# A change to a kernel

A Trainium2 kernel in raw Bass. Each change is traced through the code before it is run; then its result is given, and at the end why.

## The inputs

From the reference program:

~~~python
D_MODEL = 1024
BATCH = 1
SEQ = 128
DEPTH = 2
DEC_BATCH = 1
DEC_SEQ = 1024
PAST_LEN = 128
GRID_W = 64
N_MIXERS = 2
N_HYENA = (DEPTH + 1) // 2
N_SSD = DEPTH // 2
RMS_EPS = 1e-6
HY_SHORT_W = 3
HY_EMB = 33
HY_BANDS = (HY_EMB - 1) // 2
HY_HIDDEN = 64
HY_SHORT_DECAY_FRAC = 0.3
HY_LONG_DECAY_FRAC = 1.5
HY_DECAY_TARGET = 1e-2
HY_MAX_DECAY = math.log(HY_DECAY_TARGET) / HY_SHORT_DECAY_FRAC
HY_MIN_DECAY = math.log(HY_DECAY_TARGET) / HY_LONG_DECAY_FRAC
SSD_D_INNER = 2 * D_MODEL
SSD_HEAD_DIM = 64
SSD_HEADS = SSD_D_INNER // SSD_HEAD_DIM
SSD_GROUPS = 4
SSD_STATE = 128
SSD_CONV_W = 5
SSD_CHUNK = 128
SSD_XBC = SSD_D_INNER + 2 * SSD_GROUPS * SSD_STATE
SSD_IN = SSD_D_INNER + SSD_XBC + 2 * SSD_HEADS
N_EXPERTS = 16
EXPERT_FF = 1024
EC_FACTOR = 2
kernel_name = 'hybrid_hyena_ssd_expert_choice_dit_step'
~~~

The reference program's inputs, by name, type and shape:

~~~text
x_prompt: float32 [1, 128, 1024]
x_sample: float32 [1, 1024, 1024]
state_ssd: float32 [1, 1, 2, 32, 64, 128]
c: float32 [1, 1024]
c_ctx: float32 [1024]
norm_g: float32 [2, 2, 1024]
ada_w: float32 [2, 1024, 6144]
ada_b: float32 [2, 6144]
hy_in_w: float32 [1, 1024, 3072]
hy_in_b: float32 [1, 3072]
hy_short_w: float32 [1, 3, 3072]
hy_short_b: float32 [1, 3072]
hy_f_w1: float32 [1, 33, 64]
hy_f_b1: float32 [1, 64]
hy_f_w2: float32 [1, 64, 64]
hy_f_b2: float32 [1, 64]
hy_f_w3: float32 [1, 64, 2048]
hy_f_freq: float32 [1, 64]
hy_f_bias: float32 [1, 1024]
hy_out_w: float32 [1, 1024, 1024]
ssd_in_w: float32 [1, 1024, 5184]
ssd_conv_w: float32 [1, 5, 3072]
ssd_conv_b: float32 [1, 3072]
ssd_dt_bias: float32 [1, 2, 32]
ssd_A_log: float32 [1, 2, 32]
ssd_D: float32 [1, 32]
ssd_norm_g: float32 [1, 2048]
ssd_out_w: float32 [1, 2048, 1024]
moe_router: float32 [2, 1024, 16]
moe_w_gate: float32 [2, 16, 1024, 1024]
moe_w_up: float32 [2, 16, 1024, 1024]
moe_w_down: float32 [2, 16, 1024, 1024]
final_norm_g: float32 [1024]
~~~

## The kernel

This version passes the check below. Parts that the changes do not touch are left out, as marked.

~~~python
from contextlib import ExitStack
import numpy as np
import concourse.bass as bass
from concourse import mybir
F32 = mybir.dt.float32
F32R = mybir.dt.float32r
U32 = mybir.dt.uint32
ALU = mybir.AluOpType
ACT = mybir.ActivationFunctionType
AX = mybir.AxisListType
P = 128
D = 1024
KD = D // P
TILES = 9
# ... lines 15 to 19 left out
HALF = 512
HY_HID = 64
HY_EMB = 33
NFFT = 2 * LAT
HEADS = 32
# ... lines 25 to 28 left out
Z_TILES = 16
# ... lines 30 to 47 left out
    def __init__(self, eng, sem, base=0):
        self.eng, self.sem, self.base, self.n = eng, sem, base, 0
    def step(self, ins):
        ins.then_inc(self.sem, 1)
        self.n += 1
        return self.base + self.n
    def link(self, ins):
        self.eng.wait_ge(self.sem, self.step(ins))
class Mem:
# ... lines 57 to 62 left out
    def sb(self, name, shape, dt=F32):
        return self.ctx.enter_context(self.nc.sbuf_tensor(self.prefix + name, shape, dt))
    def psum(self, name="banks"):
        return self.ctx.enter_context(self.nc.psum_tensor(self.prefix + name, [P, 8, HALF], F32))
    def sem(self, name):
        sem = self.nc.alloc_semaphore(name=self.prefix + name)
        self.sems.append(sem)
        return sem
# ... lines 71 to 77 left out
        self.keep, self.ring, self.rows, self.s_in, self.s_acc = keep, ring, rows, s_in, s_acc
        self.ada = io["ada_w"].rearrange("l (u k p) n -> p l u k n", p=P, u=ADA_SLOTS)
    def load(self, sp, n):
        layer, at = n // 12, n % 12 * HALF
# ... lines 82 to 98 left out
def phase_front(nc, io, keep):
    mod = keep["modulation"]
    rows = mod.rows
    with ExitStack() as ctx:
# ... lines 103 to 114 left out
        pb = m.psum()
# ... lines 116 to 138 left out
        s_hi = m.sem("leading_ready")
# ... lines 140 to 143 left out
        def src(t):
# ... lines 145 to 170 left out
            def _(pool):
                for n, name in enumerate(("hy_f_b1", "hy_f_b2", "hy_f_freq")):
                    for half in range(2):
                        pool.dma_start(stage[F_ROW + n:F_ROW + n + 1, 3, half * HY_HID:(half + 1) * HY_HID], io[name]
                                       ).then_inc(s_stage, 16)
                for n, (source, at, cnt) in enumerate(keep["param_rows"]):
                    pool.dma_start(stage[at[1]:at[1] + cnt, at[0], :], source).then_inc(s_stage, 16)
                pool.dma_start(d_all[:, :], io["ssd_D"].partition_broadcast(P)).then_inc(s_d, 16)
# ... lines 179 to 339 left out
        pb = m.psum()
# ... lines 341 to 348 left out
        s_hi = m.sem("leading_ready")
# ... lines 350 to 356 left out
            def _(sp):
                for t in range(TILES):
                    b = t % RING
                    if t >= RING:
                        sp.wait_ge(s_xn, t - RING + 1)
                    sp.dma_start(xr[:, b, :], x_rows[t]).then_inc(s_x[b], 16)
                ssd_first(sp, io, keep)
# ... lines 364 to 397 left out
            def _(pe):
                for t in range(TILES):
                    pe.wait_ge(s_xn, t + 1)
                    if t >= 2:
                        pe.wait_ge(s_ea, 4 * (t - 1))
                        pe.wait_ge(s_ed, 4 * (t - 1))
                    for k in range(KD):
                        ins = pe.transpose(pb[:, 2 * (t % 2) + k // 4, (k % 4) * P:(k % 4 + 1) * P],
                                           xn[:, t % 2, k * P:(k + 1) * P], keep["ident"][:, :])
                    ins.then_inc(s_tr, 1)
# ... lines 408 to 438 left out
def hyena_weights(sp, io, keep, q):
    win = io["hy_in_w"][0].rearrange("(k p) (s j c) -> p k s j c", p=P, s=3, c=P)
    sp.dma_start(keep["hy_w"][:, q % 3, :, :], win[:, :, HY_PARTS[q % 3], q // 3, :]).then_inc(keep["s_hy_w"][q % 3], 16)
def phase_hyena_in(nc, io, keep):
    mod = keep["modulation"]
    rows = mod.rows
    with ExitStack() as ctx:
# ... lines 446 to 454 left out
        pb = m.psum()
# ... lines 456 to 463 left out
        s_u = m.sem("u_ready")
# ... lines 465 to 486 left out
        with nc.Block() as block:
# ... lines 488 to 514 left out
            def _(pe):
# ... lines 516 to 527 left out
                def turn(blk, gos):
                    b = blk % 2
                    pe.wait_ge(s_u, blk + 1)
# ... lines 531 to 549 left out
            def _(act):
# ... lines 551 to 569 left out
                def lead(q):
# ... lines 571 to 574 left out
                    act.activation(split[:, q % 2, 0, :, :], w[:, q % 3, :, :], ACT.Copy).then_inc(s_hi, 1)
                def evict_u(blk, gos):
                    b = blk % 2
                    for go in gos:
# ... lines 579 to 582 left out
                        act.activation(u_rows[:, b, tiles[0]:tiles[1], :],
                                       pb[:, 6 + go % 2, 0:(tiles[1] - tiles[0]) * P].rearrange("p (a c) -> p a c", c=P),
                                       ACT.Copy).then_inc(s_ur, 1)
# ... lines 586 to 598 left out
            def _(dve):
                def rest(q):
                    dve.wait_ge(s_hi, q + 1)
                    dve.tensor_tensor(split[:, q % 2, 1, :, :], w[:, q % 3, :, :],
                                      split[:, q % 2, 0, :, :].bitcast(F32), ALU.subtract).then_inc(s_lo, 1)
# ... lines 604 to 628 left out
                for q in range(HY_TILES):
# ... lines 630 to 638 left out
                    last = prm[:, 2, 48 + part * 8 + blk:49 + part * 8 + blk]
# ... lines 640 to 645 left out
                    if n == 1:
# ... lines 647 to 649 left out
                        dve.tensor_tensor(u[:, blk % 2, :], out[:, 0, :], out[:, 1, :], ALU.mult).then_inc(s_u, 1)
# ... lines 651 to 653 left out
            def _(pool):
                for blk in range(HY_TILES // 3):
                    pool.wait_ge(s_cv, 3 * blk + 3)
                    pool.dma_start(x0_dram[blk], out[:, 2, :]).then_inc(s_x0[blk % 2], 16)
                    pool.wait_ge(s_ur, 3 * (blk + 1))
                    pool.dma_start(u_dram[:, :, blk * P:(blk + 1) * P], u_rows[:, blk % 2, :, :]).then_inc(s_us[blk % 2], 16)
                for b in range(2):
                    pool.wait_ge(s_x0[b], 64)
                    pool.wait_ge(s_us[b], 64)
TAPS = 2 * LAT + 2 * CTX_ROWS
TAP_TILES = TAPS // P
FOLD = TAPS // 2
# ... lines 666 to 669 left out
class Filter:
    PIECES = 3
    WIDTH = FOLD // PIECES
    def __init__(self, m, io, filt, prm):
        self.io, self.filt = io, filt
# ... lines 675 to 688 left out
        io, s_in = self.io, self.s_in
        eng.dma_start(self.z[:, :], io["zfeat"]).then_inc(s_in, 16)
        eng.dma_start(self.w1[:, :], io["hy_f_w1"][0]).then_inc(s_in, 16)
        for half in range(2):
            at = slice(half * HY_HID, (half + 1) * HY_HID)
            eng.dma_start(self.w2[at, :], io["hy_f_w2"][0]).then_inc(s_in, 16)
    def products(self, pe, pb, layer):
# ... lines 696 to 698 left out
        for n in range(self.PIECES):
            for half in range(2):
                at = slice(half * HY_HID, (half + 1) * HY_HID)
                cols = n * self.WIDTH
                if layer:
                    w, src = self.w2[at, :], self.h1[at, cols:cols + self.WIDTH]
                else:
                    w, src = self.w1[:, :], self.z[:, half * FOLD + cols:half * FOLD + cols + self.WIDTH]
# ... lines 707 to 727 left out
SQ = float(np.sqrt(0.5))
RE, IM = 0, 1
BLOCKS = 9
CTX_BLOCK = 8
ORDER = (CTX_BLOCK, 0, 1, 2, 3, 4, 5, 6, 7)
U_ORDER = (CTX_BLOCK, 2, 0, 3, 1, 4, 5, 6, 7)
# ... lines 734 to 739 stand in the diff
def conv_filter_half(sp, io, keep, h):
    at = slice(h * HALF, (h + 1) * HALF)
    delta, w3, fbias = keep["conv_early"][0:3]
    s_half = keep["s_conv_half"]
    sp.dma_start(delta, io["deltas"][:, at].partition_broadcast(P)).then_inc(s_half, 16)
    for back in range(2):
        sp.dma_start(w3[back * HY_HID:(back + 1) * HY_HID, :],
                     io["hy_f_w3"][0][:, back * D + h * HALF:back * D + (h + 1) * HALF]).then_inc(s_half, 16)
    sp.dma_start(fbias, io["hy_f_bias"][:, at]).then_inc(s_half, 16)
def conv_first(sp, io, keep):
# ... lines 750 to 779 stand in the diff
        s_win = m.sem("window_ready")
        s_kp = m.sem("taps_projected")
        s_tap = m.sem("tap_windowed")
        s_dve = m.sem("dve")
        s_zk = m.sem("filter_sums")
        s_kd = m.sem("filter_block")
        s_ke = m.sem("filter_kept")
        s_zu = m.sem("input_sums")
        s_ud = m.sem("input_block")
        s_pr = m.sem("product_ready")
        s_iv = m.sem("inverse_done")
        s_ve = m.sem("inverse_kept")
        s_x0 = [m.sem(f"x0_in{b}") for b in range(2)]
# ... lines 793 to 818 stand in the diff
                    if h:
                        for half in range(2):
                            cols = slice(half * HALF, (half + 1) * HALF)
                            sp.dma_start(keep["hyout_w"][:, :, cols], io["hy_out_w"][0].rearrange("(k p) n -> p k n", p=P)[:, :, cols]
                                         ).then_inc(keep["s_hyout_w"][half], 16)
                    for ct in range(CT_HALF):
                        if ct >= 1 and ct + 1 < CT_HALF:
                            sp.wait_ge(s_g, h * CT_HALF + ct)
                            sp.dma_start(x0[(ct + 1) % 2], io["x0_dram"][h * CT_HALF + (ct + 1)]).then_inc(s_x0[(ct + 1) % 2], 16)
                        sp.wait_ge(s_g, h * CT_HALF + (ct + 1))
                        sp.dma_start(io["g_dram"][h * CT_HALF + ct], gt).then_inc(s_gs, 16)
                sp.wait_ge(s_gs, 16 * 2 * CT_HALF)
            @block.tensor
            def _(pe):
# ... lines 833 to 866 stand in the diff
                    pe.wait_ge(s_ve, h * CT_HALF)
                    for i, pair in enumerate(PAIRS):
                        if i >= 2:
                            pe.wait_ge(s_tap, h * TAP_TILES + 2 * (i - 1))
                        elif i == 1:
                            pe.wait_ge(s_g, h * CT_HALF)
                        origin = pair in WITH_ORIGIN
                        for back in range(2):
                            rows = slice(back * HY_HID, (back + 1) * HY_HID)
                            ins = pe.matmul(pb[:, 4 + 2 * (i % 2) + back, :], filt[rows, pair * P:(pair + 1) * P], w3[rows, :],
                                            start=True, stop=bool(back) or not origin)
# ... lines 878 to 889 stand in the diff
                        if ct >= 2:
                            pe.wait_ge(s_ve, h * CT_HALF + (ct - 1))
                        for g in range(3):
# ... lines 893 to 909 stand in the diff
            def _(act):
                act.wait_ge(s_negt, 16)
                with act.Fori(0, 2) as h:
                    act.wait_ge(s_half, h * 64 + 64)
                    for n in range(TAP_TILES):
                        tt = tap_tile(PAIRS[n // 2], n % 2)
# ... lines 916 to 925 stand in the diff
                            act.wait_ge(s_g, h * CT_HALF + (ct - 1))
                        v = vs[ct % 2]
                        act.activation(v[:, 0:3 * HALF].rearrange("p (a c) -> p a c", c=HALF),
                                       pb[:, 3 * (ct % 2):3 * (ct % 2) + 3, :], ACT.Copy)
                        act.activation(v[:, 3 * HALF:4 * HALF], pb[:, 6, :], ACT.Copy).then_inc(s_ve, 1)
            @block.vector
            def _(dve):
                tt_ = dve.tensor_tensor
                with dve.Fori(0, 2) as h:
                    ch = Chain(dve, s_dve, h * DVE_STEPS)
                    step = ch.step
                    def done():
                        dve.wait_ge(s_dve, ch.base + ch.n)
                    dve.wait_ge(s_iv, h * CT_HALF)
                    def q(n):
                        return taps[:, 2 * n:2 * n + 2, :]
                    def zz(n):
                        return z[:, n, :, :]
                    a, b = tmp[:, 0:2, :], tmp[:, 2:4, :]
                    stt = dve.scalar_tensor_tensor
                    for n in range(TAP_TILES):
                        i, back = n // 2, n % 2
                        dve.wait_ge(s_win, h * TAP_TILES + (n + 1))
                        if back == 0:
                            dve.wait_ge(s_kp, h * BLOCKS + (i + 1))
                        tt_(taps[:, tap_tile(PAIRS[i], back), :], pb[:, 4 + 2 * (i % 2) + back, :], win[:, n % 2, :], ALU.mult
                            ).then_inc(s_tap, 1)
                        if n in (5, 9, 13, 17):
                            k = (n - 5) // 4
                            dve.wait_ge(s_tap, h * TAP_TILES + (n + 1))
                            if k == 0:
                                dve.wait_ge(s_gs, h * 16 * CT_HALF)
                            step(tt_(zz(4 + k), q(k), q(k + 4), ALU.add))
# ... lines 959 to 1001 stand in the diff
                        dve.wait_ge(s_ud, h * BLOCKS + (at + 1))
                        done()
                        dve.wait_ge(s_pr, h * BLOCKS + at)
                        step(tt_(tmp[:, 0, :], pb[:, lo, :], kf(blk)[:, RE, :], ALU.mult))
                        step(tt_(tmp[:, 2, :], pb[:, lo, :], kf(blk)[:, IM, :], ALU.mult))
# ... lines 1007 to 1020 stand in the diff
                        dve.wait_ge(s_ve, h * CT_HALF + (ct + 1))
                        def piece(n, k=1):
# ... lines 1023 to 1025 left out
                        step(tt_(t_(0, 2), piece(2, 2), piece(4, 2), ALU.add))
                        step(tt_(t_(2, 2), piece(2, 2), piece(4, 2), ALU.subtract))
                        step(tt_(t_(4), piece(6), piece(7), ALU.add))
# ... lines 1029 to 1033 left out
                        dve.wait_ge(s_gs, (h * CT_HALF + ct) * 16)
# ... lines 1035 to 1041 left out
                        step(tt_(t_(4), t_(5), piece(1), ALU.add))
                        done()
                        step(dve.scalar_tensor_tensor(y[1], t_(6), SQ, t_(0), ALU.mult, ALU.add))
                        step(dve.scalar_tensor_tensor(y[3], t_(7), -SQ, t_(4), ALU.mult, ALU.add))
                        done()
                        dve.wait_ge(s_x0[ct % 2], h * 32 + (ct // 2 + 1) * 16)
                        step(dve.scalar_tensor_tensor(gt[:, 0:CTX_ROWS], pb[:, 7, 0:P], float(NFFT // (2 * CTX_ROWS)),
                                                      x0[ct % 2][:, 0:CTX_ROWS], ALU.mult, ALU.mult))
# ... lines 1050 to 1055 stand in the diff
        self.turned = pb[:, turn_bank:turn_bank + 2, :]
        self.logit = pb[:, logit_bank, 0:EXPERTS]
        self.aff_t = pb[0:EXPERTS, aff_bank, 0:P]
# ... lines 1059 to 1082 left out
        io, layer = self.io, self.layer
# ... lines 1084 to 1104 left out
    def keep_turned(self, act, t):
# ... lines 1106 to 1108 left out
        act.activation(self.ht[:, :, :].rearrange("p (a k) c -> p a (k c)", a=2), self.turned, ACT.Copy).then_inc(self.s_ht, 1)
# ... lines 1110 to 1162 left out
def phase_hyena_out(nc, io, keep):
    x_rows = io["x_dram"].rearrange("(t p) d -> t p d", p=P)
    with ExitStack() as ctx:
# ... lines 1166 to 1175 left out
        pb = m.psum()
# ... lines 1177 to 1182 left out
        s_hi = m.sem("leading_ready")
# ... lines 1184 to 1197 left out
        with nc.Block() as block:
# ... lines 1199 to 1229 left out
            def _(act):
                def lead(t):
# ... lines 1232 to 1235 left out
                    act.activation(g_parts[:, t % 2, 0, :, :], g[:, t % G_RING, :, :], ACT.Copy).then_inc(s_hi, 1)
                for half in range(2):
                    act.wait_ge(s_w[half], 16)
                    for piece in range(W_PIECES):
                        ks, cols = weight_piece(half, piece)
                        act.activation(w_parts[:, 0, ks, cols], w[:, ks, cols], ACT.Copy).then_inc(s_hi, 1)
# ... lines 1242 to 1255 left out
            def _(pool):
                for t in range(TILES):
                    pool.wait_ge(s_sum, t + 1)
                    pool.dma_start(x_rows[t], xr[:, t % 3, :]).then_inc(s_st[t % 3], 16)
                    router.store(pool, t)
                for b in range(3):
                    pool.wait_ge(s_st[b], 48)
                router.stored(pool)
# ... lines 1264 to 1291 left out
            def _(dve):
# ... lines 1293 to 1299 left out
                def rest(t):
                    dve.wait_ge(s_hi, lead_count(t))
                    dve.tensor_tensor(g_parts[:, t % 2, 1, :, :], g[:, t % G_RING, :, :],
                                      g_parts[:, t % 2, 0, :, :].bitcast(F32), ALU.subtract).then_inc(s_lo, 1)
# ... lines 1304 to 1340 left out
    name, half = (("moe_w_gate", 0), ("moe_w_up", 0), ("moe_w_gate", 1), ("moe_w_up", 1),
                  ("moe_w_down", 0), ("moe_w_down", 1))[j]
# ... lines 1343 to 1346 left out
        self.keep, self.pb = keep, pb
# ... lines 1348 to 1357 left out
        pb, keep, vals, idxf, four = self.pb, self.keep, self.vals, self.idxf, self.four
# ... lines 1359 to 1392 left out
        keep, pb = self.keep, self.pb
# ... lines 1394 to 1406 left out
        pb = m.psum()
# ... lines 1408 to 1411 left out
            def _(sp):
                for j in range(PIECES):
                    sp.dma_start(keep["ring"][:, j, :, :], expert_piece(io, layer, j, 0)).then_inc(keep["s_ring"][j], 16)
            @block.tensor
            def _(pe):
                choice.turn(pe)
            @block.vector
            def _(dve):
                ch = Chain(dve, s_dve)
                choice.choose(dve, ch)
                choice.tables(dve)
# ... lines 1423 to 1438 left out
        pb = m.psum()
# ... lines 1440 to 1474 left out
            def _(pool):
                for t in range(TILES):
                    pool.wait_ge(s_h, t + 1)
                    pool.dma_start(h_rows[t], hr[:, t % 2, :]).then_inc(s_hs[t % 2], 16)
# ... lines 1479 to 1585 left out
def phase_experts(nc, io, keep, layer):
    with ExitStack() as ctx:
# ... lines 1588 to 1600 left out
        pb = m.psum()
# ... lines 1602 to 1620 left out
        with nc.Block() as block:
            @block.sync
            def _(sp):
                sp.dma_start(g2[:, :], io["vec_dram"][layer, LATENT, V_G2:V_G2 + 1, :].partition_broadcast(P)).then_inc(s_g2, 16)
                for j in range(4):
                    sp.dma_start(g2c[32 * j:32 * j + 32, :],
                                 io["vec_dram"][layer, CTX, V_G2:V_G2 + 1, j * QUARTER:(j + 1) * QUARTER].partition_broadcast(32)
                                 ).then_inc(s_g2, 16)
                with sp.Fori(1, EXPERTS) as e:
                    for j in range(PIECES):
                        if j < 4:
                            sp.wait_ge(s_gu, e * 8 - (4 if j < 2 else 0))
                        else:
                            sp.wait_ge(s_dn, e * 3 - 1)
                        sp.dma_start(ring[:, j, :, :], expert_piece(io, layer, j, e)).then_inc(s_ring[j], 16)
# ... lines 1636 to 1707 left out
            def _(act):
# ... lines 1709 to 1716 left out
                def lead(e, half, part):
# ... lines 1718 to 1738 left out
            def _(dve):
                def rest(e, half, part):
                    dve.wait_ge(s_wh, e * 4 + (2 * half + part + 1))
                    ks = slice(4 * part, 4 * part + 4)
                    dve.tensor_tensor(wd[:, half, 1, ks, :], ring[:, 4 + half, ks, :], wd[:, half, 0, ks, :].bitcast(F32),
                                      ALU.subtract).then_inc(s_wl, 1)
# ... lines 1745 to 1784 left out
R_DT, R_DA, R_CUM, R_W, R_TOT = range(5)
# ... lines 1786 to 1813 left out
    at = z_tile_of(q) * P if x is None else INNER + x * P
# ... lines 1815 to 1818 left out
    win = io["ssd_in_w"][0].rearrange("(k p) n -> p k n", p=P)
    sp.dma_start(keep["ssd_w"][:, q % SSD_RING, :, :], win[:, :, tile_columns(q)]).then_inc(keep["s_ssd_w"][q % SSD_RING], 16)
def ssd_first(sp, io, keep):
    win = io["ssd_in_w"][0].rearrange("(k p) n -> p k n", p=P)
# ... lines 1823 to 1829 left out
GH = HEADS // GROUPS
# ... lines 1831 to 1837 left out
def phase_ssd_in(nc, io, keep):
    with ExitStack() as ctx:
# ... lines 1840 to 1853 left out
        pb = m.psum()
# ... lines 1855 to 1881 left out
        prm, rates, tri, ident = keep["prm"], keep["rates"], keep["tri"], keep["ident"]
# ... lines 1883 to 1918 left out
        with nc.Block() as block:
# ... lines 1920 to 2099 left out
            def _(act):
                ch = Chain(act, s_act)
                def lead(q):
# ... lines 2103 to 2135 left out
                def decays(n):
                    u = U_DECAY + n
                    slot, back = ((R_CUM, 0), (R_CUM, 1), (None, 0), (None, 1), (R_TOT, 0), (R_TOT, 1))[n]
# ... lines 2139 to 2237 left out
            def _(dve):
                ch = Chain(dve, s_dve)
                def rest(q):
                    if q >= TILES_IN:
                        return
                    dve.wait_ge(s_hi, q + 1)
                    dve.tensor_tensor(split[:, q % 2, 1, :, :], w[:, q % SSD_RING, :, :], split[:, q % 2, 0, :, :].bitcast(F32),
                                      ALU.subtract).then_inc(s_lo, 1)
                def taps(q):
# ... lines 2247 to 2295 left out
                def add(g, i, d):
                    u, nxt = step_unit(g, i, d), (i + 1) % 2
                    dve.wait_ge(s_unit, u + 1)
                    dve.wait_ge(s_dec, 2 * STEPS * g + 2 * i + d + 1)
                    dve.tensor_tensor(state[:, d, nxt, :], state[:, d, nxt, :], side(u), ALU.add).then_inc(s_side[u % 2], 1)
                def slot(g, s):
# ... lines 2302 to 2361 left out
            def _(pool):
                for q in range(TILES_IN):
# ... lines 2364 to 2368 left out
                    else:
                        pool.wait_ge(s_si, XBC_BEFORE[q] + 1)
                        group, at = (x // 4, x % 4) if x < Z_TILES else (x % 4, 4 + (x - Z_TILES) // 4)
# ... lines 2372 to 2382 left out
def phase_scan(nc, io, keep):
# ... lines 2384 to 2386 left out
    with ExitStack() as ctx:
# ... lines 2388 to 2399 left out
        part = m.sb("part", [P, 2, GW])
# ... lines 2401 to 2404 left out
        tmp = m.sb("tmp", [P, D])
        st = m.sb("stats", [P, 2])
        pb = m.psum()
# ... lines 2408 to 2436 left out
        rates, ident, tri, prm = keep["rates"], keep["ident"], keep["tri"], keep["prm"]
# ... lines 2438 to 2445 left out
        with nc.Block() as block:
            @block.sync
            def _(sp):
                def load(n):
# ... lines 2450 to 2452 left out
                    src = bass.AP(io["row_dram"].tensor, (t * 2 * HEADS + g * GH) * P, [[0, P], [HEADS * P, 2], [1, GH * P]])
# ... lines 2454 to 2582 left out
            def _(dve):
# ... lines 2584 to 2631 left out
                def residual(t):
# ... lines 2633 to 2645 left out
                    dve.tensor_tensor(xr[:, t % 2, :], xr[:, t % 2, :], tmp[:, :], ALU.add).then_inc(s_sum, 1)
# ... lines 2647 to 2689 left out
            def _(sp):
                sp.dma_start(x[:, 0, :], x_rows[0]).then_inc(s_x[0], 16)
                sp.dma_start(g[:, :], io["final_norm_g"].rearrange("(a d) -> a d", a=1).partition_broadcast(P)).then_inc(s_g, 16)
                for t in range(1, TILES):
                    sp.dma_start(x[:, t, :], x_rows[t]).then_inc(s_x[t], 16)
                for t in range(TILES):
                    sp.wait_ge(s_y, t + 1)
                    dst = io["y_prompt"][0] if t == 0 else io["y_sample"][0, (t - 1) * P:t * P, :]
                    sp.dma_start(dst, x[:, t, :]).then_inc(s_out, 16)
                sp.wait_ge(s_out, 16 * TILES)
            @block.scalar
            def _(act):
                for t in range(TILES):
                    act.wait_ge(s_x[t], 16)
                    act.activation(squares[:, t, :], x[:, t, :], ACT.Square, accum_out=st[:, t, 0:1]).then_inc(s_sq, 1)
                    act.wait_ge(s_sq, t + 1)
                    act.activation(st[:, t, 1:2], st[:, t, 0:1], ACT.Sqrt, bias=keep["eps"][:, 0:1], scale=1.0 / D
                                   ).then_inc(s_root, 1)
            @block.vector
            def _(dve):
                dve.wait_ge(s_g, 16)
                for t in range(TILES):
                    dve.wait_ge(s_root, t + 1)
                    dve.reciprocal(st[:, t, 2:3], st[:, t, 1:2]).then_inc(s_rcp, 1)
                    dve.wait_ge(s_rcp, t + 1)
                    dve.scalar_tensor_tensor(x[:, t, :], x[:, t, :], st[:, t, 2:3], g[:, :], ALU.mult, ALU.mult
                                             ).then_inc(s_y, 1)
def build(nc, io):
    with ExitStack() as ctx:
        m = Mem(nc, ctx)
        tri = m.sb("tri", [P, 5, P])
        keep = {
# ... lines 2722 to 2729 left out
            "s_const": ctx.enter_context(nc.semaphore("const_in")),
# ... lines 2731 to 2740 left out
        with nc.Block() as block:
            @block.sync
            def _(sp):
# ... lines 2744 to 2749 stand in the diff
        until_conv = ctx.enter_context(ExitStack())
        early = Mem(nc, until_conv, "early_")
        keep["filt"] = early.sb("filt", [P, FOLD])
        keep["negt"] = early.sb("negt", [P, TAP_TILES])
        ring = early.sb("ring", [P, ADA_SLOTS, ADA_K, HALF])
# ... lines 2755 to 2772 left out
        with ExitStack() as ssd:
            keep["rates"] = ssd.enter_context(nc.sbuf_tensor("rates", [P, TILES, 5, 2 * HEADS], F32))
# ... lines 2775 to 2788 left out
def shape_constants():
# ... lines 2790 to 2798 left out
        at = np.concatenate([np.arange(n), n - np.arange(n)])
        at[n] = 0
# ... lines 2801 to 2807 left out
    zfeat = np.concatenate([z1[:, :LAT], z2[:, :CTX_ROWS], z1[:, LAT:], z2[:, CTX_ROWS:]], 1)
    negt = -np.concatenate([t1, t2]).reshape(18, P).T
    negt[0, [8, 17]] = -1e4
    deltas = np.abs(np.linspace(np.log(1e-2) / 1.5, np.log(1e-2) / 0.3, D, dtype=np.float32))[None]
    b = np.arange(256)
    ang = lambda k, r_: 2 * np.pi * ((b[:, None] * (8 * k[None] + r_)) % NFFT) / NFFT
    k1, k2 = np.arange(128), np.arange(256)
    f0 = np.concatenate([np.cos(ang(k1, 0)), -np.sin(ang(k1, 0))], 1)
# ... lines 2816 to 2822 stand in the diff
    g4 = np.concatenate([np.cos(ang(k1, 4)), -np.sin(ang(k1, 4))], 1).T * 2
    inv04 = np.stack([g0, g4]).reshape(2, 2, P, 256).transpose(2, 0, 1, 3) / NFFT
    inv = []
    for r_ in (2, 1, 3):
        c, s = np.cos(ang(k2, r_)).T, np.sin(ang(k2, r_)).T
        inv.append(np.concatenate([np.concatenate([c, s], 1), np.concatenate([-s, c], 1)], 0).reshape(4, P, 512))
    inv = np.stack(inv).transpose(2, 0, 1, 3) * 2 / NFFT
# ... lines 2830 to 2845 left out
    io = {n[3:]: nc.dram_tensor(n, a.shape, F32, kind="ExternalInput").ap() for n, a in arrays.items()}
# ... lines 2847 to 2853 left out
    arrays, io = lay_out(nc, inputs)
# ... lines 2855 to 2857 left out
~~~

## The check

Each version is built for the chip and then run in the instruction-level simulator with its race detector on. The run must end, and the outputs must be finite and agree with the reference within bounds. A version can fail by a data race, a semaphore race, a deadlock, NaN or inf, wrong values, a read of memory that it has not written, or a refusal by the build. The simulator fills memory that was never written with NaN and refuses most reads of bytes that still belong to an earlier tile. The race detector takes semaphore waits and drains, with what follows from them, as order. Queue order serves between TensorE's matmuls and transposes, except in the row-tile case below; on another engine it does not order a compute instruction's write after an earlier compute instruction's read, whatever the distance. It also counts as data races, when nothing orders them, two engines on one PSUM bank and 32-partition quadrant, reads included; two matmuls from different row tiles of one tiling mode into one bank and quadrant; and two Pool instructions in which different Q7 cores both read or both write the same 16 partitions, the cores being counted from each operand's start partition. A wait on an engine's compute instruction covers its earlier compute instructions. Most reads of SBUF or PSUM bytes last written under another tensor's name are refused, padding included.

## Change 1, to the kernel above

~~~diff
--- before.py
+++ after.py
@@ -734,6 +734,14 @@
 EVEN_R = 5
 PAIRS = (8, 0, 1, 2, 3, 4, 5, 6, 7)
 WITH_ORIGIN = (8, 0)
+INPUT_SUMS = (2, 3, 0, 1, 4, 5, 6, 7)
+Y_SLOT = (0, 1, None, 2, 3, 4, 5, 6, 8)
+GROUP_AT = (0, 1024, 2048, 5120, 8192)
+FWD_SIZE = 11264
+CONV_TILES = (("transforms", [P, FWD_SIZE]), ("window", [P, 2, HALF]), ("u", [P, TILES, HALF]),
+              ("taps", [P, 2 * BLOCKS, HALF]), ("z", [P, 8, 2, HALF]), ("kf_ctx", [P, 2, HALF]))
+FWD_PIECES = (0, 5120, 8192, FWD_SIZE)
+INV_AT = (0, 2048, 5120)
 def tap_tile(pair, back):
     return 16 + back if pair == 8 else pair + 8 * back
 CT_HALF = HALF // P
@@ -750,30 +758,34 @@
     sp.dma_start(keep["negt"][:, :], io["negt"]).then_inc(keep["s_negt"], 16)
     conv_filter_half(sp, io, keep, 0)
 def phase_long_conv(nc, io, keep):
-    FW = 2 * 256 + 9 * 256
     with ExitStack() as ctx:
         m = Mem(nc, ctx, "conv_")
-        fwd = m.sb("fwd", [P, 2, FW])
+        with ExitStack() as rounded:
+            rates, win_r, ut_r, taps_r, z_r, kf_ctx_r = [
+                rounded.enter_context(nc.sbuf_tensor("conv_rounded_" + name, shape, F32R)) for name, shape in CONV_TILES]
+        rates_f, win, ut, taps, z, kf_ctx = [m.sb(name, shape) for name, shape in CONV_TILES]
+        kf_r = keep["hyena_work_r"][:, :].rearrange("p (b c n) -> p b c n", b=8, c=2)
+        kf_lat = keep["hyena_work"][:, :].rearrange("p (b c n) -> p b c n", b=8, c=2)
         inv04 = m.sb("inv04", [P, 2, 2, 256])
-        inv = m.sb("inv", [P, 3, 4, HALF])
+        inv = [rates_f[:, at:at + 4 * HALF].rearrange("p (c n) -> p c n", c=4) for at in INV_AT]
         negt = keep["negt"]
         delta, w3, fbias, tmp = keep["conv_early"]
-        win = m.sb("window", [P, 2, HALF])
-        ut = m.sb("u", [P, TILES, HALF])
-        taps = m.sb("taps", [P, 2 * BLOCKS, HALF])
-        z = m.sb("z", [P, 8, 2, HALF])
-        kf_lat = keep["hyena_work"][:, :].rearrange("p (b c n) -> p b c n", b=8, c=2)
-        kf_ctx = m.sb("kf_ctx", [P, 2, HALF])
         zflat = z[:, :, :, :].rearrange("p a b c -> p (a b c)")
         vs = [zflat[:, b * 2048:(b + 1) * 2048] for b in range(2)]
         yt = zflat[:, 4096:6144].rearrange("p (a c) -> p a c", c=256)
         gt = zflat[:, 6144:6144 + TOK]
         uflat = ut[:, :, :].rearrange("p a c -> p (a c)")
         x0 = [uflat[:, HALF + b * GAPPED:HALF + (b + 1) * GAPPED] for b in range(2)]
-        yf = taps[:, :, :].rearrange("p (b c) n -> p b c n", c=2)
+        slots = taps[:, :, :].rearrange("p (b c) n -> p b c n", c=2)
+        lead_slots = taps_r[:, :, :].rearrange("p (b c) n -> p b c n", c=2)
+        yf = [ut[:, 6:8, :] if slot is None else slots[:, slot, :, :] for slot in Y_SLOT]
         pb = m.psum()
         s_negt = keep["s_negt"]
         s_fwd = m.sem("forward_in")
+        s_in04 = m.sem("small_inverse_in")
+        s_zh = m.sem("leading_ready")
+        s_ld = m.sem("trailing_by_dve")
+        s_lp = m.sem("trailing_by_pool")
         s_inv = m.sem("inverse_in")
         s_half = keep["s_conv_half"]
         s_u = m.sem("u_in")
@@ -793,26 +805,28 @@
         s_g = m.sem("g_ready")
         s_gs = m.sem("g_stored")
         filt = keep["filt"]
-        DVE_STEPS = 15 + 9 + BLOCKS * 5 + 4 + CT_HALF * 15
+        DVE_STEPS = 12 + 2 + BLOCKS * 5 + 4 + CT_HALF * 15
         def kf(blk):
             return kf_ctx[:, :, :] if blk == CTX_BLOCK else kf_lat[:, blk, :, :]
-        def fcol(group, part, half=0):
-            if group < 2:
-                return group * 256 + part * 128
-            return 512 + (group - 2) * 768 + part * 256 + half * 128
+        def fwd(which, group, part, half, c):
+            wide = 256 if group < 2 else 768
+            at = GROUP_AT[group] + (which * 2 + c) * wide + (part * 128 if group < 2 else part * 256 + half * 128)
+            return rates[:, at:at + P]
         with nc.Block() as block:
             @block.sync
             def _(sp):
-                sp.dma_start(fwd[:, :, :], io["fwd"].rearrange("p (a b) -> p a b", a=2)).then_inc(s_fwd, 16)
                 for h in range(2):
                     if h:
                         sp.wait_ge(s_g, h * CT_HALF)
                     sp.dma_start(ut[:, :, :], io["u_dram"][:, :, h * HALF:(h + 1) * HALF]).then_inc(s_u, 16)
                     if h == 0:
-                        sp.dma_start(inv04[:, :, :, :].rearrange("p a b c -> p (a b c)"), io["inv04"]).then_inc(s_inv, 16)
-                        sp.dma_start(inv[:, :, :, :].rearrange("p a b c -> p (a b c)"), io["inv"]).then_inc(s_inv, 16)
+                        sp.dma_start(inv04[:, :, :, :].rearrange("p a b c -> p (a b c)"), io["inv04"]).then_inc(s_in04, 16)
                         sp.wait_ge(s_tap, TAP_TILES)
                         conv_filter_half(sp, io, keep, 1)
+                    sp.wait_ge(s_ud, h * BLOCKS + 5)
+                    sp.dma_start(rates_f[:, 0:8 * HALF], io["inv"][:, 0:8 * HALF]).then_inc(s_inv, 16)
+                    sp.wait_ge(s_ud, h * BLOCKS + 7)
+                    sp.dma_start(rates_f[:, INV_AT[2]:INV_AT[2] + 4 * HALF], io["inv"][:, 8 * HALF:12 * HALF]).then_inc(s_inv, 16)
                     sp.wait_ge(s_pr, h * BLOCKS + BLOCKS)
                     for ct in range(2):
                         sp.dma_start(x0[ct], io["x0_dram"][h * CT_HALF + ct]).then_inc(s_x0[ct], 16)
@@ -833,34 +847,42 @@
                 def filter_free(at, h):
                     if at >= 3:
                         pe.wait_ge(s_ke, h * BLOCKS + (at - 2))
-                    if at in (1, 3, 5):
-                        pe.wait_ge(s_zk, h * 3 + (at + 1) // 2)
                 def input_free(at, h):
                     if at < 3:
                         pe.wait_ge(s_ke, h * BLOCKS + (7 + at))
                     else:
                         pe.wait_ge(s_pr, h * BLOCKS + (at - 2))
-                    if at in (1, 2, 5):
-                        pe.wait_ge(s_zu, h * 3 + (1, 2, 5).index(at) + 1)
-                def transform(order, source, ctx_source, counter, free, h):
+                def transform(order, leading, trailing, ctx_parts, lead_ready, trail_ready, counter, free, h):
                     for at, blk in enumerate(order):
                         lo = 2 * (at % 3)
                         free(at, h)
+                        terms = []
                         for part in (RE, IM):
-                            if blk in (0, 1, CTX_BLOCK):
-                                group = 0 if blk == CTX_BLOCK else blk
-                                terms = [(fwd[:, c, fcol(group, part):fcol(group, part) + P],
-                                          source(group, c) if blk != CTX_BLOCK else ctx_source(c)) for c in range(2)]
-                                terms = [t for t in terms if t[1] is not None]
+                            if blk == CTX_BLOCK:
+                                terms += [(part, (0, part, 0, c), ctx_parts[0](c), ctx_parts[1](c)) for c in range(ctx_parts[2])]
+                            elif blk in (0, 1):
+                                terms += [(part, (blk, part, 0, c), leading(blk, c), trailing(blk, c)) for c in range(2)]
                             else:
                                 group, half = 2 + (blk - 2) // 2, blk % 2
                                 own, other = (0, 1) if part == RE else (1, 0)
-                                terms = [(fwd[:, c, fcol(group, 0, half):fcol(group, 0, half) + P],
-                                          source(2 * (group - 1) + own, c)) for c in range(2)]
-                                terms += [(fwd[:, c, fcol(group, 1 + part, half):fcol(group, 1 + part, half) + P],
-                                           source(2 * (group - 1) + other, c)) for c in range(2)]
-                            for n, (a, b) in enumerate(terms):
-                                ins = pe.matmul(pb[:, lo + part, :], a, b, start=(n == 0), stop=(n == len(terms) - 1))
+                                for which, table in ((own, 0), (other, 1 + part)):
+                                    src = 2 * (group - 1) + which
+                                    terms += [(part, (group, table, half, c), leading(src, c), trailing(src, c)) for c in range(2)]
+                        seen = set()
+                        if lead_ready[at]:
+                            pe.wait_ge(s_zh, h * 18 + lead_ready[at])
+                        for which in range(2):
+                            for part, table, lead, _ in terms:
+                                pe.matmul(pb[:, lo + part, :], fwd(which, *table), lead, start=part not in seen, stop=False)
+                                seen.add(part)
+                        by_dve, by_pool = trail_ready[at]
+                        if by_dve:
+                            pe.wait_ge(s_ld, h * 7 + by_dve)
+                        if by_pool:
+                            pe.wait_ge(s_lp, h * 11 + by_pool)
+                        for n, (part, table, _, trail) in enumerate(terms):
+                            last = n + 1 == len(terms) or terms[n + 1][0] != part
+                            ins = pe.matmul(pb[:, lo + part, :], fwd(0, *table), trail, start=False, stop=last)
                         ins.then_inc(counter, 1)
                 with pe.Fori(0, 2) as h:
                     pe.wait_ge(s_half, h * 64 + 64)
@@ -878,12 +900,17 @@
                         if origin:
                             ins = pe.matmul(pb[:, 4 + 2 * (i % 2), :], keep["ident"][0:1, :], fbias, start=False, stop=True)
                         ins.then_inc(s_kp, 1)
-                    pe.wait_ge(s_tap, h * TAP_TILES + 2)
-                    pe.wait_ge(s_fwd, 16)
-                    transform(ORDER, lambda s, c: z[:, s, c, :], lambda c: taps[:, 16 + c, :], s_kd, filter_free, h)
-                    pe.wait_ge(s_u, h * 16 + 16)
-                    transform(U_ORDER, lambda s, c: z[:, s, c, :], lambda c: ut[:, 0, :] if c == 0 else None, s_ud, input_free, h)
-                    pe.wait_ge(s_inv, 32)
+                    pe.wait_ge(s_fwd, h * 48 + 48)
+                    transform(ORDER, lambda n, c: kf_r[:, n, c, :], lambda n, c: z_r[:, n, c, :],
+                              (lambda c: kf_ctx_r[:, c, :], lambda c: taps_r[:, 16 + c, :], 2),
+                              (1, 2, 3, 5, 0, 7, 0, 9, 0),
+                              ((0, 1), (1, 0), (0, 2), (2, 3), (0, 0), (4, 0), (0, 0), (0, 5), (0, 0)), s_kd, filter_free, h)
+                    transform(U_ORDER, lambda n, c: lead_slots[:, n, c, :], lambda n, c: z_r[:, n, c, :],
+                              (lambda c: win_r[:, 0, :], lambda c: ut_r[:, 0, :], 1),
+                              (10, 12, 13, 0, 14, 16, 0, 18, 0),
+                              ((0, 6), (5, 7), (6, 0), (0, 0), (7, 0), (0, 9), (0, 0), (0, 11), (0, 0)), s_ud, input_free, h)
+                    pe.wait_ge(s_in04, 16)
+                    pe.wait_ge(s_inv, h * 32 + 32)
                     for ct in range(CT_HALF):
                         base = 3 * (ct % 2)
                         chan = slice(ct * P, (ct + 1) * P)
@@ -893,17 +920,17 @@
                             if ct == 0 and g != 1:
                                 pe.wait_ge(s_pr, h * BLOCKS + (BLOCKS if g else 7))
                             for c in range(4):
-                                pe.matmul(pb[:, base + g, :], yf[:, 2 + 2 * g + c % 2, c // 2, chan], inv[:, g, c, :],
+                                pe.matmul(pb[:, base + g, :], yf[2 + 2 * g + c % 2][:, c // 2, chan], inv[g][:, c, :],
                                           start=(c == 0), stop=(c == 3))
                         if ct >= 1:
                             pe.wait_ge(s_ve, h * CT_HALF + ct)
                             pe.wait_ge(s_g, h * CT_HALF + ct)
                         for g in range(2):
                             for c in range(2):
-                                pe.matmul(pb[:, 6, g * 256:(g + 1) * 256], yf[:, g, c, chan], inv04[:, g, c, :],
+                                pe.matmul(pb[:, 6, g * 256:(g + 1) * 256], yf[g][:, c, chan], inv04[:, g, c, :],
                                           start=(c == 0), stop=(c == 1))
                         for c in range(2):
-                            ins = pe.matmul(pb[:, 7, 0:P], yf[:, CTX_BLOCK, c, chan], inv04[:, 0, c, 0:P],
+                            ins = pe.matmul(pb[:, 7, 0:P], yf[CTX_BLOCK][:, c, chan], inv04[:, 0, c, 0:P],
                                             start=(c == 0), stop=(c == 1))
                         ins.then_inc(s_iv, 1)
             @block.scalar
@@ -916,10 +943,41 @@
                         if n >= 2:
                             act.wait_ge(s_tap, h * TAP_TILES + (n - 1))
                         act.activation(win[:, n % 2, :], delta, ACT.Exp, scale=negt[:, tt:tt + 1]).then_inc(s_win, 1)
-                    for at, blk in enumerate(ORDER):
-                        act.wait_ge(s_kd, h * BLOCKS + (at + 1))
-                        act.activation(kf(blk), pb[:, 2 * (at % 3):2 * (at % 3) + 2, :], ACT.Copy
-                                       ).then_inc(s_ke, 1)
+                        if n == 5:
+                            act.activation(kf_ctx_r[:, :, :], taps[:, 16:18, :], ACT.Copy).then_inc(s_zh, 1)
+                    def lead_filter(n):
+                        act.wait_ge(s_zk, h * 8 + (n + 1))
+                        act.activation(kf_r[:, n, :, :], z[:, n, :, :], ACT.Copy).then_inc(s_zh, 1)
+                    def keep_filter(at):
+                        act.wait_ge(s_kd, h * BLOCKS + (at + (2 if ORDER[at] in (2, 4, 6) else 1)))
+                        act.activation(kf(ORDER[at]), pb[:, 2 * (at % 3):2 * (at % 3) + 2, :], ACT.Copy).then_inc(s_ke, 1)
+                    def lead_input(i):
+                        n = INPUT_SUMS[i]
+                        act.wait_ge(s_zu, h * 8 + (i + 1))
+                        act.activation(lead_slots[:, n, :, :], ut[:, 7:9, :] if n == 3 else z[:, n, :, :], ACT.Copy).then_inc(s_zh, 1)
+                    lead_filter(0)
+                    lead_filter(1)
+                    keep_filter(0)
+                    lead_filter(2)
+                    lead_filter(3)
+                    keep_filter(1)
+                    keep_filter(2)
+                    lead_filter(4)
+                    lead_filter(5)
+                    keep_filter(3)
+                    keep_filter(4)
+                    lead_filter(6)
+                    lead_filter(7)
+                    act.wait_ge(s_u, h * 16 + 16)
+                    act.activation(win_r[:, 0, :], ut[:, 0, :], ACT.Copy).then_inc(s_zh, 1)
+                    keep_filter(5)
+                    keep_filter(6)
+                    for i in range(4):
+                        lead_input(i)
+                    keep_filter(7)
+                    keep_filter(8)
+                    for i in range(4, 8):
+                        lead_input(i)
                     for ct in range(CT_HALF):
                         act.wait_ge(s_iv, h * CT_HALF + (ct + 1))
                         if ct >= 2:
@@ -959,43 +1017,58 @@
                         if n == 13:
                             done()
                             step(tt_(a, zz(4), zz(6), ALU.add))
+                    def rest(n, lead, src, ready):
+                        dve.wait_ge(s_zh, h * 18 + ready)
+                        tt_(z_r[:, n, :, :], src, lead.bitcast(F32), ALU.subtract).then_inc(s_ld, 1)
+                    def rest_filter(n):
+                        rest(n, kf_r[:, n, :, :], zz(n), n + 2)
                     done()
                     step(tt_(b, zz(5), zz(7), ALU.add))
                     done()
-                    step(tt_(zz(0), a, b, ALU.add))
+                    tt_(zz(0), a, b, ALU.add).then_inc(s_zk, 1)
                     tt_(zz(1), a, b, ALU.subtract).then_inc(s_zk, 1)
-                    step(tt_(zz(2), zz(4), zz(6), ALU.subtract))
+                    rest_filter(0)
+                    tt_(zz(2), zz(4), zz(6), ALU.subtract).then_inc(s_zk, 1)
                     tt_(zz(3), zz(7), zz(5), ALU.subtract).then_inc(s_zk, 1)
-                    dve.wait_ge(s_zk, h * 3 + 2)
-                    for n in range(4):
+                    for n in (1, 3):
+                        step(tt_(q(n), q(n), q(n + 4), ALU.subtract))
+                    rest_filter(3)
+                    for n in (0, 2):
                         step(tt_(q(n), q(n), q(n + 4), ALU.subtract))
                     done()
                     step(tt_(q(4), q(1), q(3), ALU.add))
                     step(tt_(q(5), q(3), q(1), ALU.subtract))
                     done()
-                    step(stt(zz(4), q(5), -SQ, q(0), ALU.mult, ALU.add))
-                    step(stt(zz(5), q(4), -SQ, q(2), ALU.mult, ALU.subtract))
-                    step(stt(zz(6), q(5), SQ, q(0), ALU.mult, ALU.add))
+                    dve.wait_ge(s_zk, h * 8 + 4)
+                    stt(zz(4), q(5), -SQ, q(0), ALU.mult, ALU.add).then_inc(s_zk, 1)
+                    stt(zz(5), q(4), -SQ, q(2), ALU.mult, ALU.subtract).then_inc(s_zk, 1)
+                    rest_filter(4)
+                    stt(zz(6), q(5), SQ, q(0), ALU.mult, ALU.add).then_inc(s_zk, 1)
+                    rest_filter(5)
                     stt(zz(7), q(4), -SQ, q(2), ALU.mult, ALU.add).then_inc(s_zk, 1)
                     def x(n):
                         return ut[:, 1 + 2 * n:3 + 2 * n, :]
+                    def rest_input(n, ready):
+                        rest(n, lead_slots[:, n, :, :], x(3) if n == 3 else zz(n), ready)
                     dve.wait_ge(s_u, h * 16 + 16)
                     step(tt_(a, x(0), x(2), ALU.add))
                     step(tt_(b, x(1), x(3), ALU.add))
                     done()
                     dve.wait_ge(s_kd, h * BLOCKS + EVEN_R)
-                    step(tt_(zz(2), x(0), x(2), ALU.subtract))
-                    tt_(zz(3), x(3), x(1), ALU.subtract).then_inc(s_zu, 1)
-                    step(tt_(zz(0), a, b, ALU.add))
+                    tt_(zz(2), x(0), x(2), ALU.subtract).then_inc(s_zu, 1)
+                    tt_(x(3), x(3), x(1), ALU.subtract).then_inc(s_zu, 1)
+                    tt_(zz(0), a, b, ALU.add).then_inc(s_zu, 1)
                     tt_(zz(1), a, b, ALU.subtract).then_inc(s_zu, 1)
-                    dve.wait_ge(s_zu, h * 3 + 2)
+                    rest_input(3, 12)
+                    rest_input(0, 13)
+                    rest_input(1, 14)
                     dve.wait_ge(s_kd, h * BLOCKS + BLOCKS)
-                    step(stt(zz(4), zz(3), -SQ, x(0), ALU.mult, ALU.add))
-                    step(stt(zz(6), zz(3), SQ, x(0), ALU.mult, ALU.add))
-                    step(stt(zz(5), b, -SQ, x(2), ALU.mult, ALU.subtract))
+                    dve.wait_ge(s_zu, h * 8 + 4)
+                    stt(zz(4), x(3), -SQ, x(0), ALU.mult, ALU.add).then_inc(s_zu, 1)
+                    stt(zz(5), b, -SQ, x(2), ALU.mult, ALU.subtract).then_inc(s_zu, 1)
+                    stt(zz(6), x(3), SQ, x(0), ALU.mult, ALU.add).then_inc(s_zu, 1)
                     stt(zz(7), b, -SQ, x(2), ALU.mult, ALU.add).then_inc(s_zu, 1)
-                    dve.wait_ge(s_zu, h * 3 + 3)
-                    done()
+                    dve.wait_ge(s_zu, h * 8 + 8)
                     dve.wait_ge(s_ke, h * BLOCKS + BLOCKS)
                     for at, blk in enumerate(U_ORDER):
                         lo = 2 * (at % 3)
@@ -1007,14 +1080,14 @@
                         step(tt_(tmp[:, 3, :], pb[:, lo + 1, :], kf(blk)[:, RE, :], ALU.mult))
                         step(tt_(tmp[:, 1, :], pb[:, lo + 1, :], kf(blk)[:, IM, :], ALU.mult))
                         done()
-                        step(tt_(yf[:, blk, RE, :], tmp[:, 0, :], tmp[:, 1, :], ALU.subtract))
+                        step(tt_(yf[blk][:, RE, :], tmp[:, 0, :], tmp[:, 1, :], ALU.subtract))
                         if blk in (0, CTX_BLOCK):
-                            step(tt_(yf[:, blk, IM, :], tmp[:, 2, :], tmp[:, 3, :], ALU.add))
+                            step(tt_(yf[blk][:, IM, :], tmp[:, 2, :], tmp[:, 3, :], ALU.add))
                             done()
-                            step(dve.tensor_copy(yf[0:1, blk, RE, :], tmp[0:1, 0, :]))
-                            dve.tensor_copy(yf[0:1, blk, IM, :], tmp[0:1, 1, :]).then_inc(s_pr, 1)
+                            step(dve.tensor_copy(yf[blk][0:1, RE, :], tmp[0:1, 0, :]))
+                            dve.tensor_copy(yf[blk][0:1, IM, :], tmp[0:1, 1, :]).then_inc(s_pr, 1)
                         else:
-                            tt_(yf[:, blk, IM, :], tmp[:, 2, :], tmp[:, 3, :], ALU.add).then_inc(s_pr, 1)
+                            tt_(yf[blk][:, IM, :], tmp[:, 2, :], tmp[:, 3, :], ALU.add).then_inc(s_pr, 1)
                     done()
                     for ct in range(CT_HALF):
                         v = vs[ct % 2]
@@ -1050,6 +1123,24 @@
                         tt_(gt[:, CTX_ROWS:TOK], gt[:, CTX_ROWS:TOK], x0[ct % 2][:, LAT_AT:LAT_AT + LAT], ALU.mult
                             ).then_inc(s_g, 1)
                     assert ch.n == DVE_STEPS, ch.n
+            @block.gpsimd
+            def _(pool):
+                def rest(h, out, src, lead, ready):
+                    pool.wait_ge(s_zh, h * 18 + ready)
+                    pool.tensor_tensor(out, src, lead.bitcast(F32), ALU.subtract).then_inc(s_lp, 1)
+                def rest_block(h, n, lead, ready):
+                    rest(h, z_r[:, n, :, :], z[:, n, :, :], lead[:, n, :, :], ready)
+                for h in range(2):
+                    if h:
+                        pool.wait_ge(s_iv, h * CT_HALF)
+                    for a, b in zip(FWD_PIECES, FWD_PIECES[1:]):
+                        pool.dma_start(rates[:, a:b], io["fwd"][:, a:b]).then_inc(s_fwd, 16)
+                    rest(h, taps_r[:, 16:18, :], taps[:, 16:18, :], kf_ctx_r[:, :, :], 1)
+                    for n in (1, 2, 6, 7):
+                        rest_block(h, n, kf_r, n + 2)
+                    rest(h, ut_r[:, 0, :], ut[:, 0, :], win_r[:, 0, :], 10)
+                    for n, ready in ((2, 11), (4, 15), (5, 16), (6, 17), (7, 18)):
+                        rest_block(h, n, lead_slots, ready)
 class Router:
     def __init__(self, m, io, keep, layer, pb, turn_bank, logit_bank, aff_bank):
         self.io, self.keep, self.layer = io, keep, layer
@@ -2744,6 +2835,8 @@
                 sp.dma_start(tri[:, :, :], io["tri"].rearrange("p (a b) -> p a b", b=P)).then_inc(keep["s_const"], 16)
         hyena = ctx.enter_context(ExitStack())
         early = Mem(nc, hyena, "hyena_")
+        with nc.sbuf_tensor("hyena_rounded_work", [P, KD * D], F32R) as rounded:
+            keep["hyena_work_r"] = rounded
         keep["hyena_work"] = early.sb("work", [P, KD * D])
         keep["hyout_w"] = keep["hyena_work"][:, :].rearrange("p (k n) -> p k n", k=KD)
         keep["s_hyout_w"] = [early.sem(f"hyout_w_in{half}") for half in range(2)]
@@ -2816,7 +2909,14 @@
     f0[:, 128] = (-1.0) ** b
     f4 = np.concatenate([np.cos(ang(k1, 4)), -np.sin(ang(k1, 4))], 1)
     fwd = [f0, f4] + [x for r_ in (2, 1, 3) for x in (np.cos(ang(k2, r_)), np.sin(ang(k2, r_)), -np.sin(ang(k2, r_)))]
-    fwd = np.concatenate(fwd, 1).reshape(2, P, -1).transpose(1, 0, 2)
+    fwd = np.concatenate(fwd, 1).astype(np.float32).reshape(2, P, -1).transpose(1, 0, 2)
+    def leading(a):
+        bits = np.ascontiguousarray(a, dtype=np.float32).view(np.uint32)
+        return ((bits + np.uint32(0x800)) & np.uint32(0xFFFFF000)).view(np.float32)
+    fwd_hi = leading(fwd)
+    fwd_lo = leading(fwd - fwd_hi)
+    edges = (0, 256, 512, 1280, 2048, 2816)
+    fwd = np.concatenate([part[:, :, a:b].reshape(P, -1) for a, b in zip(edges, edges[1:]) for part in (fwd_hi, fwd_lo)], 1)
     g0 = np.concatenate([np.cos(ang(k1, 0)), -np.sin(ang(k1, 0))], 1).T * 2
     g0[0] = 1.0
     g0[128] = (-1.0) ** b
~~~

### Trace

1. Hunks in order.
- Constants: `INPUT_SUMS`, `Y_SLOT`, `GROUP_AT`, `FWD_SIZE`, `CONV_TILES`, `FWD_PIECES`, `INV_AT`.
- Allocation: six F32R tensors `conv_rounded_*` are opened and closed, then six F32 tensors of the same shapes; `kf_r` comes from `hyena_work_r`; `inv` lies inside `rates_f`; `yf` is remapped; semaphores `s_in04`, `s_zh`, `s_ld`, `s_lp`.
- `DVE_STEPS`, `fwd()`; sync queue: forward load removed, `inv` loaded per half after `s_ud`.
- TensorE: `s_zk`/`s_zu` waits removed; three-pass `transform` on banks 0..5; inverse through `yf[...]`, `inv[g]`.
- ScalarE: leading copies on `s_zh`, interleaved with `keep_filter`.
- VectorE: `rest` on `s_ld`; eight increments each of `s_zk`, `s_zu`; `x(3)` overwritten in place.
- New Pool block: `fwd` loads, trailing parts on `s_lp`.
- `build`: `hyena_rounded_work`; host table split into `fwd_hi`, `fwd_lo`.

2. Two names on one set of bytes. Are `z_r` and `z` the same storage? The F32R tensors are freed when `rounded` exits, and `m.sb` then allocates the same shapes in the same order. The code relies on the overlap; the Trainium skill does not say where the allocator places them. If they did not overlap, two copies of 48128 words (188 KiB each) would exceed a partition, so overlap is the only workable case.

3. The check refuses most reads of bytes last written under another tensor's name. Reads, with their last writers:
- `rates` (TensorE): written by `pool.dma_start(rates[:, a:b], ...)`, pieces 0..5120..8192..11264, the full range, in both halves.
- `inv[g]`: `rates_f` 0..4096 and 5120..7168, written by the two sync DMAs under `rates_f`.
- `kf_ctx_r`, `kf_r[n]`, `win_r[0]`, `lead_slots[n]`: written by ScalarE under those names, and read through `lead.bitcast(F32)` of the same tensor.
- `z_r[n]`: VectorE writes n = 0, 3, 4, 5 and Pool 1, 2, 6, 7 for the filter; VectorE 3, 0, 1 and Pool 2, 4..7 for the input. All eight are covered both times.
- `kf(blk)`: rewritten by `keep_filter` under the F32 name before the products.
- `zz(4)`..`zz(7)` read in `zz(2)`, `zz(3)`: still the `z` sums, since `rest_filter(4)` comes later.
- `yf[blk]`: written under `taps` or `ut`, and read so. `x0` covers `uflat` from 512 and is loaded under `ut`; `ut_r` touches only row 0.
No read crosses names.

4. Counts per half. `s_zh`: 1 (context), 2..9 (filter n gives n+2), 10 (`win_r`), 11..18 for inputs 2, 3, 0, 1, 4, 5, 6, 7; total 18. `s_ld`: 0, 3, 4, 5, then 3, 0, 1; total 7. `s_lp`: 1 context, 2..5 for n = 1, 2, 6, 7, 6 for `ut_r`, 7..11 for 2, 4..7; total 11. Steps: four tap sums, `a`, `b`, four `q` differences, two more give 12; the input side gives 2. This matches `12 + 2`, assuming no further step in the lines left out.

5. TensorE waits. Block `blk` ≥ 2 uses sources 2g−2 and 2g−1 with g = 2+(blk−2)//2. Filter: block 2 needs sources 2, 3, lead 5, trail (`s_ld` 2, `s_lp` 3); block 4 needs lead 7, `s_ld` 4; block 6 needs lead 9, `s_lp` 5. Input: block 2 needs lead 12, trail (5, 7); block 0 lead 13, `s_ld` 6; block 1 lead 14, `s_ld` 7; block 4 lead 16, `s_lp` 9; block 6 lead 18, `s_lp` 11. Every entry agrees with step 4. `start=part not in seen` starts each bank once, and RE and IM sit in separate banks.

6. `kf(blk)` overwrites `kf_r[blk]`. Block 2 (at=3) overwrites source 2, also read by block 3 (at=4): the wait is `s_kd` ≥ 3+2 = 5, which covers it. Block 3 waits for 5, block 7 for 9. The VectorE or Pool reads of `kf_r` precede those counts through the `s_ld`/`s_lp` waits. No cycle arises: `filter_free(4)` needs `s_ke` ≥ 2, issued before `keep_filter(3)`; at=8 needs `s_ke` ≥ 6 and lead 9, both ahead of `keep_filter(7)`.

7. VectorE reuse, filter side. `zz(4)`..`zz(7)` are overwritten after `dve.wait_ge(s_zk, h * 8 + 4)`, which covers their reads. In-place `z_r[n]` follows `s_zh` ≥ n+2, after `s_zk` ≥ n+1. `lead_slots[2]`, `[3]` overwrite `q(2)`, `q(3)`: `s_zu` ≥ 1 comes from an instruction later than the last `stt` that reads `q(2)`, and a wait covers earlier instructions. `lead_slots[0..7]` leaves `taps[16:18]` alone.

8. VectorE reuse, input side. `zz(2)`, `zz(0)`, `zz(1)` overwrite `z_r` after `s_kd` ≥ 5 (blocks 8, 0, 1, 2, 3), which follows Pool's `s_lp` 3. In-place `x(3)` follows `done()` on `b`. `zz(4)`..`zz(7)` follow `s_kd` ≥ 9. Values: `zz(3)` was x3−x1 and `x(3)` now holds it, unchanged for the two `stt` lines.

9. Product slots. U_ORDER writes: block 8 to slot 8 after at=0; block 2 to `ut[6:8]`, after `s_zu` ≥ 8 and `rest_input(3)` on the same engine, covered by that wait; ScalarE's read of `ut[7:9]` is covered by `s_zh` 12. Block 0 to slot 0 (`s_ud` ≥ 3). Block 3 to slot 2 (`s_ud` ≥ 4, last use of source 2). Block 1 to slot 1; block 4 to slot 3; block 5 to slot 4 (`s_ud` ≥ 7); block 6 to slot 5; block 7 to slot 6 (`s_ud` ≥ 9). Slot 8 is `taps[16:18]`, last read by filter at=0. Block 2's output survives the `x0` load only if 512+2·`GAPPED` ≤ 3072; `GAPPED` is not printed, and a value near `TOK` plus a few columns fits.

10. `inv` over the forward tables. The first load covers 0..4096 (groups 0, 1, part of 2), last used at at=4; it waits `s_ud` ≥ 5. The second covers 5120..7168 (group 3), last used at at=6; it waits for 7. Pool reloads for h=1 after `s_iv` ≥ 4. `s_fwd` is waited at 48 and 96, `s_inv` at 32 and 64, both full totals, and second-half increments follow the first-half waits through `s_iv` and `s_ud`.

11. Half boundary. The `ut` reload waits `s_g` ≥ 4, which follows `s_ve` and `s_iv`, so TensorE has read `ut[6:8]`. `win_r[0]` overwrites window n=16: `lead_filter` waits on `s_zk`, later than every tap product. For h=1, `win[0]` follows ScalarE's `s_iv` waits; the left-out line 915 is not judged. `kf_ctx_r` at n=5 follows `s_tap` ≥ 4, covering tiles 16, 17, and the earlier products. `hyout_w` loads after `s_pr` ≥ 18.

12. Legality. Pool touches only SBUF, every operand starting at partition 0, so cores keep their partitions. The Trainium skill, "DMA: Bandwidth & Descriptors", states that a float32r destination always casts and that casts need GpSimd; the `fwd` loads are on Pool. A Pool `tensor_tensor` with F32R output is new; the Trainium skill does not say it is refused or allowed.

13. Space. Words: 48128 + `inv04` 1024 = 49152, against 29696+4608+1024+6144 = 41472 before? Recount: tiles are 11264+1024+4608+9216+8192+1024 = 35328, which corrects step 2 (138 KiB, still too large twice). New 36352; old 24064+4608+1024+6144 = 35840. Growth is 2 KiB; the total cannot be formed.

14. Table layout and values. Groups have sizes 1024, 1024, 3072, 3072, 3072, ordered (which, c, column), matching `GROUP_AT` and `fwd()`. The passes sum hi·lead, lo·lead, hi·trail, dropping only a term near 2^-24.

15. Weighing. No traced access lacks an order, no wait cycles, and counts agree. Open risks are the build (Pool F32R output, 2 KiB growth) and `GAPPED`. The riskiest new access is the `inv` load over live forward tables, closed by `sp.wait_ge(s_ud, h * BLOCKS + 5)` and `+ 7`. The forecast is a pass.

Verdict before the run: it passes the check (chance of passing: 72 in 100).

### Result

The version passed the check. It also gave the right result on a Trainium2 chip.

## Why change 1 passed

A near version read memory that it had not written, or went out of bounds:

~~~text
RuntimeError: Attempt to read data for sbuf tensor conv_rounded_transforms (id: 37) accessed memory that's potentially conflicting with
  - conv_transforms (line 64, 
~~~

From that version to this one:

~~~diff
--- before.py
+++ after.py
@@ -818,8 +818,4 @@
                 for h in range(2):
                     if h:
-                        sp.wait_ge(s_iv, h * CT_HALF)
-                    for a, b in zip(FWD_PIECES, FWD_PIECES[1:]):
-                        sp.dma_start(rates_f[:, a:b], io["fwd"][:, a:b]).then_inc(s_fwd, 16)
-                    if h:
                         sp.wait_ge(s_g, h * CT_HALF)
                     sp.dma_start(ut[:, :, :], io["u_dram"][:, :, h * HALF:(h + 1) * HALF]).then_inc(s_u, 16)
@@ -1136,4 +1132,8 @@
                     rest(h, z_r[:, n, :, :], z[:, n, :, :], lead[:, n, :, :], ready)
                 for h in range(2):
+                    if h:
+                        pool.wait_ge(s_iv, h * CT_HALF)
+                    for a, b in zip(FWD_PIECES, FWD_PIECES[1:]):
+                        pool.dma_start(rates[:, a:b], io["fwd"][:, a:b]).then_inc(s_fwd, 16)
                     rest(h, taps_r[:, 16:18, :], taps[:, 16:18, :], kf_ctx_r[:, :, :], 1)
                     for n in (1, 2, 6, 7):
~~~

The change puts two tensors on one set of bytes: the F32R `conv_rounded_transforms` (`rates`) and the F32 `conv_transforms` (`rates_f`). The deciding rule comes from the check: most reads of bytes last written under another tensor's name are refused. TensorE reads the forward tables through `fwd()`, which returns `rates[:, at:at + P]`, so the load must write under `rates`. `pool.dma_start(rates[:, a:b], io["fwd"][:, a:b])` does, over 0..5120, 5120..8192 and 8192..11264, in both halves.

The near version loaded them with `sp.dma_start(rates_f[:, a:b], ...)`. Its message names exactly that pair: a read of `conv_rounded_transforms` conflicting with `conv_transforms`. It does not name the reader; likely the first transform matmul.

The queue had to change with the name. The Trainium skill, "DMA: Bandwidth & Descriptors", states that a float32r destination always casts and that casting DMAs are issued from GpSimd only. `pool.wait_ge(s_iv, h * CT_HALF)` moved along, keeping the second half's reload behind the inverse matmuls that read `inv` in the same bytes. The `inv` loads stay legal on the sync queue because they are written and read under `rates_f`. The near version on a chip is not run.

The trace in hindsight. Step 3 decided it, pairing `rates` with its Pool writer; step 12 supplied the queue rule. Step 2's "48128 words (188 KiB each)" is false: 35328 words, 138 KiB, corrected in step 13. Step 13's old totals, "41472" and then "35840", are both false, the second leaving out a 1024-word tile: 5632+1024+6144+1024+4608+9216+8192+1024 = 36864. Against 36352 now, the tiles shrink by 512 words, so the "Growth is 2 KiB" of step 13, repeated in step 15, is false: they shrink by 2 KiB. Step 14's "a term near 2^-24" was a guess about F32R rounding. Steps 4 and 9 rested on left-out lines (`step` calls, `GAPPED`), step 2 on a guess about the allocator. Step 11 is false in calling line 915 left out: it is printed and only sets `tt`. The pass settles the Pool F32R output, the fit in SBUF, `GAPPED` and `DVE_STEPS`; the near version's message confirms the overlap. The chip run gave right values.

To carry over. When an F32R tensor and an F32 tensor share bytes, list every read with the name of its last writer, DMA loads included. A load into the F32R name is a cast, so check that it sits on the GpSimd queue and keeps the wait that guards its reload.
